# A change to a kernel

A Trainium2 kernel in raw Bass. Each change is traced through the code before it is run; then its result is given, and at the end why.

## The inputs

From the reference program:

~~~python
D_MODEL = 2048
BATCH = 1
SEQ = 512
DEPTH = 1
DEC_BATCH = 8
DEC_SEQ = 1
PAST_LEN = 2048
PAGE_SIZE = 128
N_HEADS = 16
N_KV_HEADS = 2
HEAD_DIM = 64
GROUP = N_HEADS // N_KV_HEADS
ATTN_WIDTH = N_HEADS * HEAD_DIM
KV_WIDTH = N_KV_HEADS * HEAD_DIM
WINDOW = 128
BLOCK = WINDOW
ROPE_THETA = 10000.0
CONV_WIDTH = D_MODEL // 2
CONV_K = 3
D_FF = 5632
PLE_DIM = 256
RMS_EPS = 1e-6
IN_COLS = ATTN_WIDTH + 2 * KV_WIDTH + 3 * CONV_WIDTH + 2 * D_MODEL
kernel_name = "hybrid_swa_sink_shortconv_convffn_step"
_drawn_inputs = setup_inputs
def setup_inputs(seed: int = 0) -> dict:
    key = jax.random.key(seed)
    ks = jax.random.split(key, 26)
    f32 = jnp.float32
    def nrm(k, shape, scale=1.0):
        return jax.random.normal(k, shape, f32) * scale
    def gain(k):
        return 1.0 + 0.05 * jax.random.normal(k, (DEPTH, D_MODEL), f32)
    return {
        "x_prompt": nrm(ks[0], (BATCH, SEQ, D_MODEL)),
        "x_sample": nrm(ks[1], (DEC_BATCH, DEC_SEQ, D_MODEL)),
        "state_attn_k": nrm(ks[2], (DEPTH, DEC_BATCH, WINDOW, N_KV_HEADS, HEAD_DIM)),
        "state_attn_v": nrm(ks[3], (DEPTH, DEC_BATCH, WINDOW, N_KV_HEADS, HEAD_DIM)),
        "state_conv": nrm(ks[4], (DEPTH, DEC_BATCH, CONV_K - 1, CONV_WIDTH)),
        "state_ffn_conv": nrm(ks[5], (DEPTH, DEC_BATCH, CONV_K - 1, D_FF)),
        "p_prompt": nrm(ks[6], (DEPTH, BATCH, SEQ, PLE_DIM)),
        "p_sample": nrm(ks[7], (DEPTH, DEC_BATCH, DEC_SEQ, PLE_DIM)),
        "norm_mix_pre": gain(ks[8]),
        "norm_mix_post": gain(ks[9]),
        "norm_ffn_pre": gain(ks[10]),
        "norm_ffn_post": gain(ks[11]),
        "w_in": nrm(ks[12], (DEPTH, D_MODEL, IN_COLS), D_MODEL ** -0.5),
        "attn_sinks": nrm(ks[13], (DEPTH, N_HEADS), 0.5),
        "conv_w": nrm(ks[14], (DEPTH, CONV_K, CONV_WIDTH), CONV_K ** -0.5),
        "w_attn_branch": nrm(ks[15], (DEPTH, ATTN_WIDTH, D_MODEL), ATTN_WIDTH ** -0.5),
        "w_conv_branch": nrm(ks[16], (DEPTH, CONV_WIDTH, D_MODEL), CONV_WIDTH ** -0.5),
        "b_gate": nrm(ks[17], (DEPTH, 2, D_MODEL), 0.02),
        "w_o": nrm(ks[18], (DEPTH, D_MODEL, D_MODEL), D_MODEL ** -0.5),
        "w_ffn_up": nrm(ks[19], (DEPTH, D_MODEL, 2 * D_FF), D_MODEL ** -0.5),
        "ffn_conv_w": nrm(ks[20], (DEPTH, CONV_K, D_FF), CONV_K ** -0.5),
        "ffn_conv_b": nrm(ks[21], (DEPTH, D_FF), 0.02),
        "w_ffn_down": nrm(ks[22], (DEPTH, D_FF, D_MODEL), D_FF ** -0.5),
        "w_ple": nrm(ks[23], (DEPTH, PLE_DIM, D_MODEL), PLE_DIM ** -0.5),
        "w_ple_gate": nrm(ks[24], (DEPTH, D_MODEL, D_MODEL), D_MODEL ** -0.5),
    }
def setup_inputs(seed=0):
    import zlib
    import numpy as np
    out = dict(_drawn_inputs(seed))
    spreads = {}
    factors = {'attn_sinks': 8.0, 'b_gate': 8.0, 'ffn_conv_b': 5.062}
    for name, (base, spread) in spreads.items():
        noise = np.random.default_rng([zlib.crc32(name.encode()), seed]).standard_normal(out[name].shape)
        drawn = base * np.exp(spread * noise) if base else spread * noise
        out[name] = __import__('jax').numpy.asarray(drawn.astype(out[name].dtype))
    for name, factor in factors.items():
        out[name] = (out[name] * factor).astype(out[name].dtype)
    return out
~~~

## The kernel

This version passes the check below. Parts that the changes do not touch are left out, as marked.

~~~python
from contextlib import ExitStack
import concourse.bass as bass
from concourse import mybir
import numpy as np
P = 128
D = 2048
KD = D // P
TP, TS = 512, 8
T = TP + TS
HALF = T // 2
HD, NH, NKV, GRP = 64, 16, 2, 8
KA = NH * HD // P
FF = 5632
KF = FF // P
PLE = 256
KP = PLE // P
BLK = 128
NB = TP // BLK
EPS = 1e-6
SCALE = HD ** -0.5
KH = 8
U_Q, U_CONV, U_SIG = 2, 6, 18
U_BR = 32
U_AT = U_BR + KD // 2
U_O = U_AT + KD // 2
U_UP = U_O + KD // 2
U_DOWN = U_UP + KF
DOWN_NK = (8, 8, 6)
U_GATE = U_DOWN + 8 * 3
U_END = U_GATE + KD // 2
SETS = ((0, U_BR, 8), (U_O, 8, 8), (U_UP, KF, 8),
        (U_DOWN, 8, 8), (U_DOWN + 8, 8, 8), (U_DOWN + 16, 8, 6), (U_GATE, 8, 8))
NBR = 2 * KD
PLAIN = (0, U_UP, U_GATE)
CONV_H = 14 * U_BR + 7 * (U_AT - U_BR)
BR_H = 14 * U_BR + 7 * (U_O - U_BR)
PLE_H = BR_H + 14 * (U_UP - U_O)
NPH = 8
R_CONV = U_BR + 1
R_O = R_CONV + KD // 2
R_PLE = R_O + KD // 2
NR = R_PLE + 1 + U_END - U_UP
def kind(u):
    return "g" if u < U_Q or u >= U_SIG else "q" if u < U_CONV else "CuB"[(u - U_CONV) % 3]
def gate_of(u):
    return u if u < U_Q else u - U_SIG + U_Q
ATT = {U_CONV + 7: 0, U_CONV + 10: 1, **{U_SIG + n: n + 2 for n in range(14)}}
# ... lines 48 to 53 stand in the diff
def gates_of(u):
    m = 2 * (u - U_BR)
    first = [m - 1] if u > U_BR and u != U_AT else []
    late = [LATE_GATES[u]] if u in LATE_GATES else []
    return first + late + ([m] if u not in (U_AT - 1, U_O) else [])
GATES = [m for u in range(U_BR, U_O + 1) for m in gates_of(u)]
GATE_AT = {m: p for p, m in enumerate(GATES)}
TURN = {u + 1: n for u, n in ATT.items() if u != LAST}
STORING = [u for u in range(U_BR) if kind(u) in "qgB"]
def stores_before(u):
    return sum(w < u and w % 2 == u % 2 for w in STORING)
def h_of(u, j, h=0):
    if u < U_BR:
        return 14 * u + 2 * j + h
    if u < U_O:
        return 14 * U_BR + 7 * (u - U_BR) + j
    return BR_H + 14 * (u - U_O) + 2 * j + h + (NPH if u >= U_UP else 0)
def r_of(u):
    if u < U_BR:
        return u + 1
    if u < U_O:
        return R_CONV + (u - U_BR) // 2
    return R_O + u - U_O + (1 if u >= U_UP else 0)
def unit_of(r):
    if r < R_CONV:
        return r - 1
    if r < R_O:
        return U_BR + 2 * (r - R_CONV) + 1
    return U_O + r - R_O - (1 if r > R_PLE else 0)
C_MIXPRE, C_MIXPOST, C_FFNPRE, C_FFNPOST = 0, KD, 2 * KD, 3 * KD
C_CONVW = 4 * KD
C_BGATE = C_CONVW + 3 * KA
C_FCONVW = C_BGATE + 2 * KD
C_FCONVB = C_FCONVW + 3 * KF
NCHAN = C_FCONVB + KF
def build(nc, sstream, x_in, p_in, chan_in, sinkp_in, sinks_in, cstate_in, fstate_in,
# ... lines 90 to 93 left out
    with ExitStack() as ctx:
# ... lines 95 to 100 left out
        def at(name, shape, offset, dt=f32):
# ... lines 102 to 110 left out
        def sub(name, shape, dt=f32):
            t_ = at(name, shape, o[0], dt)
            o[0] += -(-int(np.prod(shape[1:])) // 8) * 32
# ... lines 114 to 146 left out
        kT_sb = sub("kT_sb", [P, BLK + T])
        v_tok = sub("v_tok", [P, NB + 1, P])
# ... lines 149 to 167 left out
        SR = 3 * 32 + GRP
        k_cache = sub("k_cache", [P, TS, BLK])
        v_cache = sub("v_cache", [P, TS, P])
        ss_sb = sub("ss_sb", [SR, TS // 2, BLK])
# ... lines 172 to 178 left out
        q_blk = [sub(f"q_blk{i}", [P, 2, BLK]) for i in range(2)]
        before = sub("before", [P, BLK])
        half_of = sub("half_of", [P, 2, BLK])
        s_sb = sub("s_sb", [P, 4, BLK])
        pT_sb = sub("pT_sb", [P, 2, 4, BLK])
        aw = sub("aw", [P, 2, T])
# ... lines 185 to 225 left out
        SPAN = 87
# ... lines 227 to 247 left out
        pair = [ctx.enter_context(nc.psum_tensor(f"pair{i}", [P, 2, 512], f32)) for i in range(4)]
        bank = [pair[2][:, 0, :], pair[2][:, 1, :], pair[3][:, 0, :], pair[3][:, 1, :]]
        def keys_of(g, j):
            return bank[g].rearrange("p (v j s) -> p v j s", v=2, j=2)[:, :, j, :]
# ... lines 252 to 255 left out
        def both(i):
            return pair[i][:, :, 0:HALF]
# ... lines 258 to 273 left out
        def earlier(u, s=None):
# ... lines 275 to 309 left out
        PLE_S = len(SPLIT)
# ... lines 311 to 355 left out
        def halves(s, h):
            kh = SETS[s][2] // 2
            return slice(h * kh, (h + 1) * kh)
# ... lines 359 to 373 left out
        def sem(name):
            return ctx.enter_context(nc.semaphore(name))
# ... lines 376 to 396 left out
        pool_set = sem("pool_set")
# ... lines 398 to 403 left out
        v_stored = sem("v_stored")
# ... lines 405 to 427 left out
        a_rdy = sem("a_rdy")
# ... lines 429 to 491 left out
        def rows_merged(eng, rows):
            eng.wait_ge(merged_ready, rows)
        block = ctx.enter_context(nc.Block())
        @block.sync
        def _(sp):
# ... lines 497 to 513 left out
            def kv_piece(q, a, b, done):
                c = slice(a % KH * P, (a % KH + b - a) * P)
# ... lines 516 to 591 left out
            sp.wait_ge(a_rdy, 16)
# ... lines 593 to 753 left out
        def _(pe):
            def quarter_of(k):
                return s_raw[0][k // KH], s_raw[0][2 + k // KH], slice(k % KH * P, (k % KH + 1) * P)
            def x_half(k, h):
                return raw4[:, 2 * (k // KH) + h, k % KH, :]
            def square_sum():
                pe.wait_ge(sq_added, KD - 1)
                for h in range(2):
                    mm = pe.matmul(pair[1][:, h, 0:HALF], ones[:, :],
                                   sqacc1[:, h * HALF:(h + 1) * HALF], start=True, stop=True)
                mm.then_inc(sum_ready, 1)
            pe.wait_ge(pool_set, 1)
            for n in range(9):
                pe.matmul(pair[0][:, 0, 0:P], ones[:, :], ones[:, :], start=True, stop=True)
            for k in range(KD):
# ... lines 769 to 771 left out
                for n, w in enumerate(quarter_of(k)[:2]):
# ... lines 773 to 776 left out
                    for h in range(2):
                        mm = pe.matmul(pair[2 + n][:, h, 0:HALF], w[:, quarter_of(k)[2]], x_half(k, h),
                                       start=k == 0, stop=k == KD - 1, skip_group_check=True)
                mm.then_inc(kv_used, 1)
            def v_turn():
                pe.wait_ge(scaled, 4)
                for b in range(NB):
                    pe.transpose(bank[2][:, b * P:(b + 1) * P], vT_sb[:, b * P:(b + 1) * P],
                                 ident[:, :])
                pe.transpose(bank[3][0:TS, 0:P], vT_sb[:, TP:T], ident[:, :]).then_inc(v_turned, 1)
            def sample_scores():
                pe.wait_ge(qs_rdy, KA)
                pe.wait_ge(k_placed, 1)
                pe.wait_ge(kc_in, 48)
                for g in range(NKV):
                    for n in range(TS):
                        r = 32 * (2 * g + n % 2)
                        mm = pe.matmul(bank[2 * g][r:r + GRP, (n // 2) * P:(n // 2 + 1) * P],
                                       q_s[HD * g:HD * g + HD, :, n],
                                       k_cache[HD * g:HD * g + HD, n, :], start=True, stop=True)
                    mm.then_inc(sample_pe, 1)
            def sample_turn():
                pe.wait_ge(sample_dve, 3)
                for n in range(TS // 2):
                    mm = pe.transpose(bank[1][:, n * SR:(n + 1) * SR], ss_sb[:, n, :],
                                      ident[0:SR, 0:SR])
                mm.then_inc(sample_pe, 1)
            def sample_values():
                pe.wait_ge(sample_dve, 4)
                for g in range(NKV):
                    for n in range(TS):
                        r = 32 * (2 * g + n % 2)
                        mm = pe.matmul(bank[0][HD * g:HD * g + HD, n * TS:(n + 1) * TS],
                                       v_cache[:, n, HD * g:HD * g + HD], pTs_sb[:, n // 2, r:r + GRP],
                                       start=True, stop=True)
                mm.then_inc(sample_pe, 1)
            def scores(n):
                blk, w = step_of(n)
                pe.wait_ge(q_in[n % 2], 16 * (n // 2 + 1))
                if n == 0:
# ... lines 817 to 829 stand in the diff
                for h in range(4):
                    mm = pe.transpose(bank[3][:, h * BLK:(h + 1) * BLK], s_sb[:, h, :], ident[:, :])
                mm.then_inc(pT_ready, 1)
            def values(n):
                blk = step_of(n)[0]
# ... lines 835 to 846 stand in the diff
                    return {0: v_turn}
                if u == U_CONV + 3:
                    return {0: sample_scores}
                if u == U_CONV + 4:
                    return {0: sample_turn, 3: sample_values}
                here = {}
                if u in TURN or u in ATT:
                    here[-1] = lambda: (scores(ATT[u]) if u in ATT else None,
                                        values(TURN[u]) if u in TURN else None)
                if u in ATT:
                    here[4] = lambda: turn(ATT[u])
                if u == LAST:
                    here[5] = lambda: values(ATT[u])
                return here
            banks = [(0, 0), (0, 1), (1, 0), (1, 1)]
            def bank_of(j, parity):
                a, b = banks[(parity, 3, parity, 2, parity, 3, parity)[j]]
                return pair[a][:, b, 0:HALF]
            def banks_free(s, u, j, parity):
                copies = 1 - earlier(u, s)
                if j == 0 and not (isinstance(u, int) and u < 2):
                    pe.wait_ge(c21_out, u - 1)
                if j == 1 and not (isinstance(u, int) and u == 0):
                    pe.wait_ge(c12_out, u)
                if j == 2:
                    pe.wait_ge(r1_out, u + copies)
                if j == 3 and not (isinstance(u, int) and u == 0):
                    pe.wait_ge(c11_out, u)
                if j == 4:
                    pe.wait_ge(r2_out, u + copies)
                if j == 5:
                    pe.wait_ge(r5_out, u + copies)
                if j == 6:
                    pe.wait_ge(c22_out, u + 1)
                if isinstance(u, int) and u - 1 in PLAIN and j == 3:
# ... lines 882 to 884 left out
            def x_sum(n):
# ... lines 886 to 888 left out
                for h in range(2):
                    mm = pe.matmul(pair[2][:, h, 0:HALF], ones[:, :],
                                   sq_x[n % 7][:, h * HALF:(h + 1) * HALF],
                                   start=n == 0, stop=False, skip_group_check=True)
                mm.then_inc(xsq_summed, 1)
            def rest_of_sum():
                pe.wait_ge(sq_added, KD - 1 + KD - 7)
                for h in range(2):
                    mm = pe.matmul(pair[2][:, h, 0:HALF], ones[:, :],
                                   sq_sum[:, h * HALF:(h + 1) * HALF],
                                   start=False, stop=True, skip_group_check=True)
                mm.then_inc(sum_ready, 1)
            def plain_unit(s, also={}):
# ... lines 902 to 911 left out
                for k in range(nk * 2):
# ... lines 913 to 921 left out
                    for row, n, h in blocks(k):
# ... lines 923 to 927 left out
                        mm = pe.matmul(pair[a][:, b, 0:HALF],
                                       s_raw[r % 2][2 * n + k // KH][:, row % KH * P:(row % KH + 1) * P], src,
                                       start=row == 0, stop=row == nk * 2 - 1, skip_group_check=True)
                    if k >= 2:
                        mm.then_inc(v_used, 1)
                    if k in also:
                        also[k]()
            def split_plain_unit():
                pe.wait_ge(root_rdy, 1)
                for k in range(KD):
# ... lines 938 to 946 left out
                    for (wt, r), (n, h, b) in order:
                        mm = pe.matmul(pair[h][:, b, 0:HALF],
# ... lines 949 to 951 left out
                                       stop=k == KD - 1 and r is x_lo, skip_group_check=True)
                        if k == KD - 1 and r is x_lo and (n, h) == (0, 0):
                            mm.then_inc(v_used, 1)
                    if k >= 3:
                        mm.then_inc(v_used, 1)
            def raw_product(s, u, j, parity):
# ... lines 958 to 963 left out
                for h in range(2):
# ... lines 965 to 981 left out
                    for kk in range(kh):
# ... lines 983 to 985 left out
                        mm = pe.matmul(out, w[:, kk * P:kk * P + P], src[:, k, :],
                                       start=j in (0, 1, 3) and k == 0, stop=k == nk - 1,
                                       skip_group_check=True)
                    mm.then_inc(v_used, 1)
# ... lines 990 to 1002 left out
            def split_product(s, u, j, parity, weights):
# ... lines 1004 to 1008 left out
                for h in range(2):
# ... lines 1010 to 1012 left out
                    for kk in range(kh):
                        k = h * kh + kk
                        for n, (wt, r) in enumerate(((v_hi, hi), (v_hi, lo), (v_lo, hi))):
                            mm = pe.matmul(out, wt[:, slot, kk * P:kk * P + P], r[:, k, :],
                                           start=j in (0, 1, 3) and k == 0 and n == 0,
                                           stop=k == nk - 1 and n == 2,
                                           skip_group_check=True)
                    mm.then_inc(v_used, 1)
# ... lines 1021 to 1038 left out
            def half_sums(phase):
                pe.wait_ge(sq_h_added, added_squares(phase, 31))
                pe.matmul(pair[2][:, 1, 0:HALF], ones[:, :], sq_acc[:, 1, :],
                          start=True, stop=True).then_inc(half_rdy, 1)
                pe.matmul(pair[2][:, 0, 0:HALF], ones[:, :], sq_acc[:, 0, :],
                          start=True, stop=False)
            def last_square(phase):
                pe.wait_ge(sq_h_rdy, 32 * phase + 32)
                pe.matmul(pair[2][:, 0, 0:HALF], ones[:, :], sq_h[:, 1, :],
                          start=False, stop=True).then_inc(half_rdy, 1)
            def token_sums(h, squares, first, last):
                for b, t in enumerate(SPANS):
                    mm = pe.matmul(pair[2][0:SPAN, h, 504 + b:505 + b], squares[:, t:t + SPAN], ones[:, 0:1],
                                   start=first and b == 0, stop=last, skip_group_check=True)
                if last:
                    mm.then_inc(half_rdy, 1)
            def spread(h):
                pe.wait_ge(inverted, 2 - h)
                for b, t in enumerate(SPANS):
                    mm = pe.matmul(pair[2][:, h, t:t + SPAN],
                                   inv[0:SPAN, 3 * h + b:3 * h + b + 1].to_broadcast([SPAN, P]),
                                   spread_id[0:SPAN, 0:SPAN], start=True, stop=True, skip_group_check=True)
                mm.then_inc(half_rdy, 1)
            def ple_tile(t):
# ... lines 1063 to 1075 left out
                for kk in range(KP):
                    w = slice((2 * (t % 2) + kk) * P, (2 * (t % 2) + kk + 1) * P)
                    for n, (wt, r) in enumerate(((v_hi, p_hi), (v_hi, p_lo), (v_lo, p_hi))):
                        for h in range(2):
                            mm = pe.matmul(pair[acc][:, h, 0:HALF], wt[:, (PLE_S + i) % 4, w],
                                           r[:, kk, h * HALF:(h + 1) * HALF],
                                           start=kk == 0 and n == 0, stop=kk == KP - 1 and n == 2)
                mm.then_inc(v_used if t % 2 else ple_done, 1)
# ... lines 1084 to 1087 left out
            def branch_unit(u):
                hi, lo = (cf_hi, cf_lo) if u < U_AT else (af_hi, af_lo)
                for j in range(7):
# ... lines 1091 to 1096 left out
                    for k in range(KC):
                        for i, (wt, r) in enumerate(((v_hi, hi[j]), (v_hi, lo[j]), (v_lo, hi[j]))):
                            mm = pe.matmul(out, wt[:, n % 4, k * P:k * P + P], r[:, k, :],
                                           start=j in (0, 1, 3) and k == 0 and i == 0,
                                           stop=k == KC - 1 and i == 2, skip_group_check=True)
                    mm.then_inc(v_used, 1)
# ... lines 1103 to 1113 left out
            for s in range(2, S_GATE + 1):
                if s == S_GATE:
# ... lines 1116 to 1118 left out
                    for n in range(2):
                        pe.matmul(pair[3][:, 1, 0:HALF], ones[:, :], chan[:, 0:HALF], start=True, stop=True)
# ... lines 1121 to 1124 left out
                    pe.matmul(pair[3][:, 1, 0:HALF], ones[:, :], chan[:, 0:HALF], start=True, stop=True)
# ... lines 1126 to 1128 left out
        def _(act):
            def warm(func, n):
                nc.scalar.activation(table_out[:, n:n + 1], chan[:, 0:1], func)
            def root(n):
                act.wait_ge(sum_ready, n + 1)
                act.wait_ge(pool_set, 2)
                nc.scalar.activation(two(rstd[:, :]), both(2 if n else 1), ACT.Sqrt, scale=1.0 / D,
                                     bias=eps).then_inc(root_rdy, 1)
            def half_root(phase, h):
                if phase == 0:
                    act.wait_ge(half_rdy, 2 - h)
                    nc.scalar.activation(rstd[:, h * HALF:(h + 1) * HALF], pair[2][:, h, 0:HALF], ACT.Sqrt,
# ... lines 1141 to 1143 left out
                nc.scalar.activation(inv[0:SPAN, 3 * h:3 * h + 3], pair[2][0:SPAN, h, 504:507], ACT.Sqrt,
# ... lines 1145 to 1162 left out
            act.wait_ge(pool_set, 1)
# ... lines 1164 to 1221 left out
            def copied(u, j, dst, done):
                act.wait_ge(v_used, h_of(u, j, 1) + 1)
                a, b = ((0, u % 2), (1, 1), (0, u % 2))[j]
                nc.scalar.activation(dst, pair[a][:, b, 0:HALF], ACT.Copy).then_inc(done, 1)
            def fourth(u, dst):
                act.wait_ge(v_used, h_of(u, 6, 1) + 1)
                nc.scalar.activation(dst, pair[0][:, u % 2, 0:HALF], ACT.Copy).then_inc(c21_out, 1)
# ... lines 1229 to 1271 left out
            def plain_unit(s, d11, d12, d22, d21):
# ... lines 1273 to 1283 left out
                for dst, (a, b), done in ((d11, (3, 0) if u else (0, 1), c11_out), (d12, (1, 1), c12_out),
# ... lines 1285 to 1287 left out
                    nc.scalar.activation(dst, pair[a][:, b, 0:HALF], ACT.Copy).then_inc(done, 1)
# ... lines 1289 to 1329 left out
            def y_square(u, m):
# ... lines 1331 to 1336 left out
                if u == U_UP - 1 and m == 3:
                    act.wait_ge(v_used, h_of(u, 6, 1) + 1)
                    src = pair[0][:, u % 2, 0:HALF]
# ... lines 1340 to 1364 left out
                return evac
            def p_high():
                act.wait_ge(p_ready, 16)
                for k in range(KP):
                    nc.scalar.activation(p_hi[:, k, :], p_raw[:, k, :], ACT.Copy).then_inc(p_split_hi, 1)
            def wo_evac(u, i):
                y_evac(True, True)(u, i)
                if u == U_UP - 1 and i == 7:
                    p_high()
            def sigmoid_g(u, n):
                if u == 0:
                    act.wait_ge(scaled, n + 1)
                for e in ((c11_out, c12_out), (c22_out, c21_out))[n]:
                    act.wait_ge(e, u + 1)
                i = gate_of(u)
                act.wait_ge(bias_half, 1)
                nc.scalar.activation(d_h[u % 2][:, n, :], d_h[u % 2][:, n, :], ACT.Tanh, scale=0.5,
                                     bias=chan[:, C_BGATE + KD * n + i:C_BGATE + KD * n + i + 1])\
                  .then_inc(gate_rdy, 1)
            def exponentials(n):
                act.wait_ge(m_ready, n + 1)
                if n:
                    act.wait_ge(pT_ready, n)
                for h in range(4):
                    nc.scalar.activation(s_sb[:, h, :], current(h // 2)[:, h % 2, :], ACT.Exp, scale=SCALE,
                                         bias=small[:, 1, h:h + 1],
                                         accum_out=small[:, 3, h:h + 1])
                nc.scalar.activation(small[:, 4, 0:4], small[:, 2, 0:4], ACT.Exp)\
                  .then_inc(e_ready, 1)
            def attention_out(n):
                blk, w = step_of(n)
                if blk == 0:
                    act.wait_ge(as_rdy, 1)
                    if w:
                        act.wait_ge(af_stored, 32 * w)
                    nc.scalar.activation(aw[:, :, TP:T], as_st[:, 2 * w:2 * w + 2, :], ACT.Copy)
                act.wait_ge(pv_ready, n + 1)
                nc.scalar.activation(aw[:, :, blk * BLK:(blk + 1) * BLK],
                                     bank[2][:, 0:256].rearrange("p (v s) -> p v s", v=2),
                                     ACT.Copy).then_inc(a_rdy, 1)
            def conv_first(m):
                for n in range(2):
                    act.wait_ge(z_rdy, 2 * m + n + 1)
                    if m:
                        act.wait_ge(cf_stored, 16 * m)
                    c = C_CONVW + 2 * KA + 2 * m + n
                    nc.scalar.activation(cv[n][:, 0:TP], d_h[(U_CONV + 3 * m + 1) % 2][:, n, 0:TP],
                                         ACT.Copy, scale=chan[:, c:c + 1]).then_inc(conv_tap, 1)
            def sample_scaled():
                act.wait_ge(sample_pe, 2)
                act.wait_ge(pool_set, 5)
                for r in (64, 96):
                    nc.scalar.activation(ss_sb[r:r + GRP, :, :],
                                         bank[2][r:r + GRP, :].rearrange("p (n s) -> p n s", n=TS // 2),
                                         ACT.Copy, scale=SCALE).then_inc(sample_act, 1)
            def sample_exp():
                act.wait_ge(sample_dve, 2)
                nc.scalar.activation(ss_sb[:, :, :], ss_sb[:, :, :], ACT.Exp).then_inc(sample_act, 1)
                nc.scalar.activation(small[0:SR, 2, 0:4], small[0:SR, 1, 0:4], ACT.Exp)\
                  .then_inc(sample_act, 1)
            def h_evac(u, i):
                d, k = d_h[u % 2], kind(u)
                late = 7 if u == 1 else 0
                if i == 0 and 1 < u < U_CONV + 3:
                    fourth(u - 1, d_h[(u - 1) % 2][:, 1, 0:HALF])
                if u and kind(u - 1) == "g" and i - late in (0, 1):
                    sigmoid_g(u - 1, i - late)
                if i == (0 if is_first(u) else 1):
                    if stores_before(u):
                        act.wait_ge(h_stored[u % 2], 16 * stores_before(u))
                    if k == "B":
                        act.wait_ge(z_rdy, 2 * ((u - U_CONV) // 3) + 2)
                    if U_CONV + 3 <= u <= U_SIG + 1 and kind(u - 2) == "u":
                        act.wait_ge(cv_rdy, 2 * ((u - 2 - U_CONV) // 3) + 1)
                    copied(u, 0, d[:, 0, 0:HALF], r1_out)
                if i == 3:
# ... lines 1441 to 1644 left out
            def last_sigmoids():
# ... lines 1646 to 1651 left out
                nc.scalar.activation(d[:, 1, 0:HALF], pair[0][:, u % 2, 0:HALF], ACT.Sigmoid)\
# ... lines 1653 to 1655 left out
        def _(dve):
# ... lines 1657 to 1705 left out
                dve.tensor_tensor(x_tile(k), x_tile(k), two(rstd[:, :]), ALU.mult).then_inc(h_rdy, 1)
            def states():
                dve.wait_ge(tab_ready, 16 * 7)
                for nb, wcol, state, dst in ((KA, C_CONVW, cst_sb, cs_s), (KF, C_FCONVW, fst_sb, fs_s)):
                    if nb == KF:
                        dve.wait_ge(state_done, 1)
                    for j, o_ in ((0, dst), (1, cst_tmp)):
                        st.done(dve.tensor_tensor(
                            o_[:, 0:nb, :], state[:, :, :, j],
                            chan[:, wcol + nb * j:wcol + nb * (j + 1)].unsqueeze(2)
                            .to_broadcast([P, nb, TS]), ALU.mult))
                    st.wait()
                    dve.tensor_tensor(dst[:, 0:nb, :], dst[:, 0:nb, :], cst_tmp[:, 0:nb, :],
                                      ALU.add).then_inc(state_done, 1)
            def kv_evac(n):
                dve.wait_ge(kv_used, KD)
                dve.tensor_tensor(two((k_in, vT_sb)[n][:, :]), both(2 + n), two(rstd[:, :]), ALU.mult)\
                   .then_inc(scaled, 1)
            def sine(r):
                dve.wait_ge(rope_in[r % 2], 64 * (r // 2 + 1))
                if r == 0:
                    dve.wait_ge(tab_ready, 16 * 7)
                dve.tensor_tensor(rope_s[r % 2][:, :], rope_s[r % 2][:, :], sin[:, :], ALU.mult)\
                   .then_inc(rope_mul, 1)
            def cosine(r):
                src = d_h[(U_Q + r // 2) % 2][:, r % 2, :] if r < KA else k_in[:, :]
                dve.wait_ge(rope_in[r % 2], 64 * (r // 2 + 1))
                dve.tensor_tensor(src, src, cos[:, :], ALU.mult).then_inc(rope_mul, 1)
            def turn_q(r):
                src = d_h[(U_Q + r // 2) % 2][:, r % 2, :] if r < KA else k_in[:, :]
                dst = src if r < KA else kT_sb[:, BLK:BLK + T]
                dve.wait_ge(rope_mul, 2 * r + 2)
                dve.tensor_tensor(dst, src, rope_s[r % 2][:, :], ALU.add).then_inc(rope_done, 1)
            def q_sample(r):
                dve.wait_ge(rope_done, r + 1)
# ... lines 1741 to 1748 stand in the diff
                dve.tensor_copy(k_cache[:, :, 0], kT_sb[:, BLK + TP:BLK + T]).then_inc(k_placed, 1)
            sm = small[0:SR, :, 0:TS // 2]
            def per_row(col):
                return sm[:, col, :].unsqueeze(2).to_broadcast([SR, TS // 2, BLK])
            def sample_max():
                dve.wait_ge(sample_pe, 1)
                dve.wait_ge(pool_set, 5)
                for r in (0, 32):
                    st.done(dve.tensor_scalar(ss_sb[r:r + GRP, :, :],
                                              bank[0][r:r + GRP, :].rearrange("p (n s) -> p n s", n=TS // 2),
                                              SCALE, None, ALU.mult))
                st.wait()
                dve.wait_ge(sample_act, 2)
                st.done(dve.tensor_reduce(sm[:, 0, :], ss_sb[:, :, :], AX.X, ALU.max))
            def sample_shift():
                st.wait()
                st.done(dve.tensor_scalar(sm[:, 0, :], sm[:, 0, :], sinks[0:SR, :], None, ALU.max))
                st.wait()
                dve.tensor_scalar(sm[:, 1, :], sm[:, 0, :], -1.0, sinks[0:SR, :], ALU.mult, ALU.add)\
                   .then_inc(sample_dve, 1)
                dve.tensor_tensor(ss_sb[:, :, :], ss_sb[:, :, :], per_row(0), ALU.subtract)\
                   .then_inc(sample_dve, 1)
            def sample_prob():
                dve.wait_ge(sample_act, 4)
                st.done(dve.tensor_reduce(sm[:, 3, :], ss_sb[:, :, :], AX.X, ALU.add))
                st.wait()
                st.done(dve.tensor_tensor(sm[:, 3, :], sm[:, 3, :], sm[:, 2, :], ALU.add))
                st.wait()
                st.done(dve.reciprocal(sm[:, 4, :], sm[:, 3, :]))
                st.wait()
                dve.tensor_tensor(ss_sb[:, :, :], ss_sb[:, :, :], per_row(4), ALU.mult)\
                   .then_inc(sample_dve, 1)
            def sample_turned():
                dve.wait_ge(sample_pe, 3)
                dve.tensor_copy(pTs_sb[:, :, :],
                                bank[1][:, 0:TS // 2 * SR].rearrange("p (a b) -> p a b", a=TS // 2))\
                   .then_inc(sample_dve, 1)
            def sample_out():
                dve.wait_ge(sample_pe, 4)
                dve.tensor_copy(as_st[:, :, :],
                                bank[0][:, 0:TS * GRP].rearrange("p (n t) -> p t n", n=TS))\
                   .then_inc(as_rdy, 1)
            def wrap(n, g):
# ... lines 1792 to 1794 left out
                here = before[:, :].unsqueeze(1).to_broadcast([P, 2, BLK])
                data = previous(g) if first_key(n) == 0 else here
                dve.copy_predicated(current(g), here.bitcast(mybir.dt.uint32), data).then_inc(wrapped, 1)
            def shifts(n):
                w = step_of(n)[1]
                sk = sinkp[:, 4 * w:4 * w + 4]
                for g in range(NKV):
# ... lines 1802 to 1811 left out
            def probabilities(n):
# ... lines 1813 to 1818 left out
                dve.tensor_tensor(s_sb[:, :, :], s_sb[:, :, :],
                                  small[:, 5, 0:4].unsqueeze(2).to_broadcast([P, 4, BLK]),
                                  ALU.mult).then_inc(prob_ready, 1)
            def turned(n):
# ... lines 1823 to 1825 left out
                for j in range(2):
                    dve.tensor_tensor(pT_sb[:, j, :, :], bank[3].rearrange("p (h s) -> p h s", h=4),
                                      half_of[:, j, :].unsqueeze(1).to_broadcast([P, 4, BLK]),
# ... lines 1829 to 1883 left out
            def attention_form(w, j):
                to = last_forms if w == 3 else cv_forms
                b11, b12, b21, b22 = aw[:, 0, 0:HALF], aw[:, 0, HALF:T], aw[:, 1, 0:HALF], aw[:, 1, HALF:T]
                if j == 1:
                    dve.wait_ge(a_rdy, 4 * w + 4)
# ... lines 1889 to 1999 left out
            def x_bank(u):
                return pair[0][:, u % 2, 0:HALF]
            y_bank, z_bank = pair[1][:, 0, 0:HALF], pair[1][:, 1, 0:HALF]
# ... lines 2003 to 2471 left out
            def last_x():
# ... lines 2473 to 2478 left out
                def half_product(k, h):
                    row = y_sb[:, k, h * HALF:(h + 1) * HALF]
                    return dve.scalar_tensor_tensor(out=row, in0=row, scalar=gain(k),
                                                    in1=pair[2][:, h, 0:HALF], op0=ALU.mult, op1=ALU.mult)
# ... lines 2483 to 2639 left out
            dve.wait_ge(pool_set, 7)
# ... lines 2641 to 2705 left out
        def _(pool):
            pool.memset(ones[:, :], 1.0).then_inc(pool_set, 1)
            pool.memset(eps, EPS).then_inc(pool_set, 1)
            pool.memset(kT_sb[:, 0:BLK], 0.0).then_inc(pool_set, 1)
            pool.memset(v_tok[:, 0, :], 0.0).then_inc(pool_set, 1)
# ... lines 2711 to 2725 left out
            def first_part(u):
                w, h = max(u - 2, U_BR - 1), u % 2
                c = slice(h * 4 * P, (h + 1) * 4 * P)
                pool.wait_ge(v_lo_rdy, s_of(w, 1, h) + 1)
                pool.wait_ge(s2_done, sums_of(w, h))
                pool.dma_start(s_one[:, c], sstream[r_of(u), 2, :, c]).then_inc(s1_pair[h], 16)
            def second_part(u):
                h = u % 2
                c = slice(h * 4 * P, (h + 1) * 4 * P)
                pool.wait_ge(s1_pair[h], 32 * ((u - U_BR) // 2) + 16)
                pool.dma_start(s_one[:, c], sstream[r_of(u), 3, :, c], accum_op=ALU.add).then_inc(s1_pair[h], 16)
            def half_turn(r):
                u = U_Q + r // 2
                if r < KA:
                    for n in ((c11_out, c12_out), (c22_out, c21_out))[r % 2]:
                        pool.wait_ge(n, u + 1)
                    src = d_h[u % 2][:, r % 2, :]
                else:
                    src = k_in
                if r >= 2:
                    pool.wait_ge(rope_done, r - 1)
                for to, of in ((0, 32), (32, 0), (64, 96), (96, 64)):
                    pool.dma_start(rope_s[r % 2][to:to + 32, :], src[of:of + 32, :])\
                        .then_inc(rope_in[r % 2], 16)
            add_first_sum(2)
            for u in range(U_Q, U_CONV):
                add_first_sum(u + 1)
                if u == U_Q:
                    pool.wait_ge(h_rdy, KD)
                    pool.wait_ge(scaled, 4)
                    pool.memset(sq_acc[:, :, :], 0.0).then_inc(sq_h_added, 1)
                    pool.dma_start(vT_out, vT_sb[:, TP - BLK:T]).then_inc(tail_out, 16)
                half_turn(2 * (u - U_Q))
                half_turn(2 * (u - U_Q) + 1)
            add_first_sum(U_CONV + 1)
            half_turn(KA)
            add_first_sum(U_CONV + 2)
            pool.wait_ge(rope_done, KA + 1)
# ... lines 2764 to 2770 stand in the diff
            pool.dma_start(v_cache[0:1, :, :], v_new[:, :]).then_inc(kc_in, 16)
            pool.memset(ss_sb[:, :, :], 0.0).then_inc(pool_set, 1)
            add_first_sum(U_CONV + 4)
            add_first_sum(U_CONV + 5)
            pool.wait_ge(as_rdy, 1)
            def q_load(n):
                blk, w = step_of(n)
                pool.dma_start(q_blk[n % 2][:, :, :],
                               q_scr[:, 2 * w:2 * w + 2, blk * BLK:(blk + 1) * BLK])\
                    .then_inc(q_in[n % 2], 16)
            for i in range(2):
                pool.wait_ge(h_stored[i], 16 * stores_before(U_CONV + i))
            pool.dma_start(before[:, :], mask_in[:, 0, :]).then_inc(mask_ready, 16)
            pool.dma_start(half_of[:, :, :], mask_in[:, 1:3, :]).then_inc(mask_ready, 16)
            q_load(0)
            q_load(1)
            for n in range(16):
                if n + 2 < 16:
                    pool.wait_ge(sc_ready, 2 * n + 2)
                    q_load(n + 2)
                if n == 2:
                    add_first_sum(U_SIG + 1)
                if n == 14:
                    first_part(U_BR)
                    first_part(U_BR + 1)
                    second_part(U_BR)
                    second_part(U_BR + 1)
                if n % 4 == 3:
                    w = n // 4
                    if w == 3:
                        first_part(U_BR + 2)
                        second_part(U_BR + 2)
                        first_part(U_BR + 3)
                        second_part(U_BR + 3)
                    pool.wait_ge(af_rdy, 4 * w + 4)
                    pool.dma_start(af_scr[0:4, :, w, :].rearrange("n p t -> p n t"),
                                   aw.rearrange("p r (h t) -> p (r h) t", h=2)).then_inc(af_stored, 16)
# ... lines 2808 to 2820 left out
            for z in fzb:
                pool.memset(z[:, 0:2], 0.0).then_inc(pool_set, 1)
# ... lines 2823 to 2828 left out
def kernel(**inputs):
    import concourse.bacc as bacc
    from concourse.bass_utils import run_bass_kernel_spmd
    v = {n: np.asarray(a) for n, a in inputs.items()}
    f = np.float32
    pairs = np.concatenate([np.r_[HD * t:HD * t + HD, HD * (t + GRP):HD * (t + GRP) + HD]
                            for t in range(GRP)])
    w_in, up, down = v["w_in"][0], v["w_ffn_up"][0], v["w_ffn_down"][0]
    qw, kvw = w_in[:, 0:NH * HD], w_in[:, NH * HD:NH * HD + 2 * P]
    c0 = NH * HD + 2 * P
    cw = KA * P
    def quads(w1, w2, k1, k2):
        nk, nt = len(k1), w1.shape[1] // P
        out = np.zeros((nt, 4, P, KH * P), f)
        for n, (w, k) in enumerate(((w1, k1), (w1, k2), (w2, k1), (w2, k2))):
            rows = np.concatenate([w[P * b:P * b + P] for b in k])
            out[:, n, :, :nk * P] = (rows.reshape(nk, P, nt, P).transpose(2, 1, 0, 3)
# ... lines 2846 to 2859 left out
    conv = np.stack([pairs_of(w_in[:, c0 + o:c0 + o + cw]) for o in (cw, 2 * cw, 0)], 1)
    sparts = [quads(kvw[:, 0:P], kvw[:, P:2 * P], lower, upper), gates[0:U_Q], pairs_of(qw[:, pairs]),
              conv.reshape(-1, 4, P, KH * P), gates[U_Q:],
              conv_pairs(v["w_conv_branch"][0]), conv_pairs(v["w_attn_branch"][0][pairs]),
              pairs_of(v["w_o"][0]), ple, quads(up[:, :FF], up[:, FF:], lower, upper)]
    for c, nk in enumerate(DOWN_NK):
        sparts.append(quads(tiles(down, 0), tiles(down, 1), range(16 * c, 16 * c + nk),
                            range(16 * c + nk, 16 * c + 2 * nk)))
    sparts.append(pairs_of(v["w_ple_gate"][0]))
    sstream = np.concatenate(sparts)
    def fmajor(a):
        return a.T.reshape(a.shape[1] // P, P, a.shape[0]).transpose(1, 0, 2)
    def cols(a):
        return a.reshape(a.shape[0], -1, P).transpose(2, 0, 1).reshape(P, -1)
    x = fmajor(np.concatenate([v["x_prompt"][0], v["x_sample"][:, 0]]))
    p = fmajor(np.concatenate([v["p_prompt"][0, 0], v["p_sample"][0, :, 0]]))
    chan = np.concatenate([cols(v["norm_mix_pre"]), cols(v["norm_mix_post"]),
                           cols(v["norm_ffn_pre"]), cols(v["norm_ffn_post"]),
                           cols(v["conv_w"][0]), cols(v["b_gate"][0]),
                           cols(v["ffn_conv_w"][0]), cols(v["ffn_conv_b"])], 1)
    sk = v["attn_sinks"][0].reshape(NKV, 4, 2)
    sinkp = np.broadcast_to(sk.transpose(1, 0, 2).reshape(1, NH), (P, NH))
    sinks = np.zeros((P, 1), f)
    for quadrant in range(4):
        g0 = GRP * (quadrant // 2)
        sinks[32 * quadrant:32 * quadrant + GRP, 0] = v["attn_sinks"][0][g0:g0 + GRP]
    def state(a, k):
        return a.reshape(TS, 2, k, P).transpose(3, 2, 0, 1)
    ks = v["state_attn_k"][0].reshape(TS, BLK, P)
    vs = v["state_attn_v"][0].reshape(TS, BLK, P)
    eye = np.eye(P, dtype=f)
    inv = (f(10000.0) ** (-np.arange(HD // 2, dtype=f) / f(HD // 2))).astype(f)
    pos = np.concatenate([np.arange(TP), np.full(TS, 2048)]).astype(f)
    ang = (pos[None, :] * inv[:, None]).astype(f)
# ... lines 2894 to 2900 stand in the diff
        kcache=ks[:, 1:].transpose(2, 0, 1), vcache=vs[:, 1:].transpose(1, 0, 2),
        kstate=ks[:, 1:], vstate=vs[:, 1:],
        cst1=v["state_conv"][0][:, 1], fst1=v["state_ffn_conv"][0][:, 1],
        ident=eye, rots=rots, mask=mask.astype(f))
    outs = dict(y=(KD, P, T), kT=(P, BLK + TS), vT=(P, BLK + TS), ctail=(P, KA, TS + 2),
                ftail=(P, KF, TS + 2), kold=(TS, BLK - 1, P), vold=(TS, BLK - 1, P),
                cold=(TS, KA * P), fold=(TS, FF))
    nc = bacc.Bacc("TRN2", target_bir_lowering=False, num_devices=1)
    arrays, args = {}, []
    for name, a in feeds.items():
        arrays[f"in_{name}"] = np.ascontiguousarray(a)
        args.append(nc.dram_tensor(f"in_{name}", list(a.shape), mybir.dt.from_np(a.dtype),
                                   kind="ExternalInput").ap())
    for name, shape in outs.items():
        args.append(nc.dram_tensor(f"out_{name}", list(shape), mybir.dt.float32,
                                   kind="ExternalOutput").ap())
    build(nc, *args)
    r = run_bass_kernel_spmd(nc, [arrays], core_ids=[0]).results[0]
    g = {n: np.asarray(r[f"out_{n}"]) for n in outs}
    def tmajor(a):
        return a.transpose(2, 1, 0).reshape(a.shape[2], -1)
    y = g["y"].reshape(D, T).T
    kt, vt = g["kT"].T, g["vT"].T
    ct, ft = tmajor(g["ctail"]), tmajor(g["ftail"])
    def new_state(old, new):
        return np.concatenate([old, new], 1)
    kn, vn = (new_state(o, t[BLK:, None]).reshape(1, TS, BLK, NKV, HD)
              for o, t in ((g["kold"], kt), (g["vold"], vt)))
    cn, fn = (new_state(o[:, None], t[2:, None])[None] for o, t in ((g["cold"], ct), (g["fold"], ft)))
    c = np.ascontiguousarray
    return (c(y[:TP])[None], c(y[TP:])[:, None],
            c(kt[:BLK]).reshape(1, 1, BLK, NKV, HD), c(vt[:BLK]).reshape(1, 1, BLK, NKV, HD),
            c(ct[:2])[None, None], c(ft[:2])[None, None], kn, vn, cn, fn)
~~~

## The check

Each version is built for the chip and then run in the instruction-level simulator with its race detector on. The run must end, and the outputs must be finite and agree with the reference within bounds. A version can fail by a data race, a semaphore race, a deadlock, NaN or inf, wrong values, a read of memory that it has not written, or a refusal by the build. The simulator fills memory that was never written with NaN and refuses most reads of bytes that still belong to an earlier tile.

## Change 1, to the kernel above

~~~diff
--- before.py
+++ after.py
@@ -48,6 +48,11 @@
 LAST = max(ATT)
 def first_key(n):
     return BLK if n % 4 == 0 else 0
+HB64 = BLK // 2
+def window(n, i):
+    if n < 2:
+        return first_key(n), 2 * BLK
+    return max(first_key(n), HB64 * i), BLK + HB64 * (i + 1)
 def step_of(n):
     return n % 4, n // 4
 LATE_GATES = {U_AT + 2: KD - 2, U_AT + 4: KD - 1}
@@ -817,13 +822,14 @@
                     pe.wait_ge(as_rdy, 1)
                 else:
                     pe.wait_ge(e_ready, n)
-                key = first_key(n)
                 for g in range(NKV):
                     for v in range(2):
-                        mm = pe.matmul(bank[g][:, v * 256 + key:(v + 1) * 256],
-                                       q_blk[n % 2][HD * g:HD * g + HD, v, :],
-                                       kT_sb[HD * g:HD * g + HD, blk * BLK + key:(blk + 2) * BLK],
-                                       start=True, stop=True)
+                        for i in range(2):
+                            a, b = window(n, i)
+                            mm = pe.matmul(bank[g][HB64 * i:HB64 * i + HB64, v * 256 + a:v * 256 + b],
+                                           q_blk[n % 2][HD * g:HD * g + HD, v, HB64 * i:HB64 * i + HB64],
+                                           kT_sb[HD * g:HD * g + HD, blk * BLK + a:blk * BLK + b],
+                                           start=True, stop=True)
                     mm.then_inc(sc_ready, 1)
             def turn(n):
                 pe.wait_ge(prob_ready, n + 1)
@@ -835,12 +841,17 @@
                 pe.wait_ge(pT_out, 2 * n + 2)
                 if n:
                     pe.wait_ge(a_rdy, n)
-                j0 = first_key(n) // BLK
+                out = bank[2][:, 0:2 * BLK].rearrange("p (v s) -> p v s", v=2)
                 for g in range(NKV):
-                    for j in range(j0, 2):
-                        mm = pe.matmul(bank[2][HD * g:HD * g + HD, 0:2 * BLK],
-                                       v_tok[:, blk + j, HD * g:HD * g + HD],
-                                       pT_sb[:, j, 2 * g:2 * g + 2, :], start=(j == j0), stop=(j == 1))
+                    pe.matmul(bank[2][HD * g:HD * g + HD, 0:2 * BLK], v_tok[:, blk, HD * g:HD * g + HD],
+                              pT_sb[:, 0, 2 * g:2 * g + 2, :], start=True, stop=False, skip_group_check=True)
+                for i in range(0 if blk else 1, 2):
+                    k = slice(HB64 * i, HB64 * i + HB64)
+                    for g in range(NKV):
+                        mm = pe.matmul(out[HD * g:HD * g + HD, :, k],
+                                       v_tok[k, blk - 1 + 2 * i, HD * g:HD * g + HD],
+                                       pT_sb[k, 1, 2 * g:2 * g + 2, k], start=False, stop=True,
+                                       skip_group_check=True)
                 mm.then_inc(pv_ready, 1)
             def between(u):
                 if u == U_CONV + 1:
@@ -1741,8 +1752,11 @@
                 dve.tensor_copy(q_s[:, r, :], d_h[(U_Q + r // 2) % 2][:, r % 2, TP:T]).then_inc(qs_rdy, 1)
             def v_tokens():
                 dve.wait_ge(v_turned, 1)
-                dve.tensor_copy(v_tok[:, 1:NB + 1, :], bank[2].rearrange("p (b s) -> p b s", b=NB))\
-                   .then_inc(v_stored, 1)
+                dve.wait_ge(pool_set, 4)
+                for i in range(2):
+                    k = slice(HB64 * i, HB64 * i + HB64)
+                    dve.tensor_copy(v_tok[k, i:NB + i, :], bank[2][k, :].rearrange("p (b s) -> p b s", b=NB))\
+                       .then_inc(v_stored, 1)
                 dve.tensor_copy(v_new[:, :], bank[3][0:TS, 0:P]).then_inc(v_stored, 1)
             def place_k():
                 dve.wait_ge(rope_done, KA + 1)
@@ -2764,7 +2778,7 @@
             pool.dma_start(kT_out, kT_sb[:, TP:BLK + T]).then_inc(tail_out, 16)
             pool.dma_start(k_cache[:, :, 1:BLK], kcache_in).then_inc(kc_in, 16)
             add_first_sum(U_CONV + 3)
-            pool.wait_ge(v_stored, 2)
+            pool.wait_ge(v_stored, 3)
             pool.wait_ge(state_done, 2)
             pool.wait_ge(tail_out, 32)
             pool.dma_start(v_cache[1:BLK, :, :], vcache_in).then_inc(kc_in, 16)
@@ -2894,7 +2908,9 @@
     rots = np.stack([np.tile(np.cos(ang), (4, 1)),
                      np.tile(np.concatenate([-np.sin(ang), np.sin(ang)]), (2, 1))]).astype(f)
     qi, ci = np.arange(BLK)[:, None], np.arange(BLK)[None, :]
-    mask = np.stack([np.where(ci > qi, -1e30, 0.0), qi > ci, qi <= ci], 1)
+    low = qi < HB64
+    mask = np.stack([np.where(ci > qi, -1e30, 0.0), np.where(low, qi <= ci, qi > ci),
+                     np.where(low, qi > ci, qi <= ci)], 1)
     feeds = dict(
         sstream=sstream, x=x, p=p, chan=chan, sinkp=sinkp, sinks=sinks,
         cstate=state(v["state_conv"][0], KA), fstate=state(v["state_ffn_conv"][0], KF),
~~~

### Trace

1. Hunks in order.
- `window(n, i)`, `HB64 = 64`: key range per query half.
- `scores`: each matmul splits into two of 64 output partitions in `bank[g]`, columns a..b per `v`; `sc_ready` unchanged.
- `values`: two `start=True` matmuls from slot `blk` and `pT_sb[:, 0]`, then 64-row matmuls from `v_tok[k, blk-1+2i]` and `pT_sb[k, 1]` into `bank[2]`; `pv_ready`.
- `v_tokens`: wait `pool_set` 4; two half-partition copies into `v_tok`; `v_stored` gains one increment.
- Pool: `v_stored` wait 2 to 3.
- Host: mask planes 1 and 2 (`half_of`) mixed by `low`.

2. Windows by hand. Column c below 128 is previous-block key c, column 128+c is current key c. n=0: (128,256) for both halves. n=1: (0,256). n=2: i=0 gives (0,192), i=1 gives (64,256). n=4: (128,192) and (128,256). n=15: as n=2. `wrap` replaces current column c where `before` is nonzero, that is c > q. For q in 0..63 the kept current columns are c ≤ q < 64, inside 128..191; columns 192..255 all have c > q and are overwritten by `copy_predicated`. For q in 64..127 the previous columns used have c > q ≥ 64, inside 64..127. Every used score is computed.

3. Are the skipped columns unwritten when `wrap` reads `previous(g)`? Skipped: partitions 64..127, columns 0..63 of each `v`. Step n=0 writes 128..255 and n=1 writes 0..255 on all partitions, for both banks and both `v`. From n=2 those columns hold earlier finite data: scores, or what another user of the bank left. `if n < 2` closes the unwritten read. The predicate is zero there, so the stale data is not copied.

4. Score matmuls in PSUM. Each has `start=True, stop=True`; outputs start at partition 0 or 64, at most 256 columns. Rows are `HD*g` for both operands, and each g has its own bank, so the two row tiles stay in separate banks. Within one bank only column tiles differ, which the Trainium skill's "PSUM — Partial Sum Buffer" permits on disjoint partitions. `mm.then_inc(sc_ready, 1)` still fires once per g, so `pool.wait_ge(sc_ready, 2 * n + 2)` holds.

5. `v_tok` layout. Block b sits in `bank[2]` columns b·128. i=0: partitions 0..63 of block b go to slot b (0..3). i=1: partitions 64..127 of block b go to slot b+1 (1..4). Slot s therefore holds the low keys of block s and the high keys of block s−1. Slot 0, high half, keeps the zero from `pool.memset(v_tok[:, 0, :], 0.0)`, the fourth `pool_set` increment. The i=0 copy now overwrites the low half of slot 0; `dve.wait_ge(pool_set, 4)` orders it after the memset. Slot 4, low half, is never written; step 7 checks for a read.

6. Masks. Original: plane 1 is `qi > ci`, with partition = key and column = query, paired with j=0 and the previous block. New `half_of[:, 0]`: low keys take `qi <= ci` (current block), high keys take `qi > ci` (previous block); this matches slot `blk`. `half_of[:, 1]`: low keys with key > query (previous block; nonzero only for query < 64), high keys with key ≤ query (current block; nonzero only for query ≥ 64). The diagonal slices `pT_sb[k, 1, .., k]` cover exactly these.

7. `values` indices. i=0: `v_tok[0:64, blk-1]`, low keys of block blk−1. i=1: `v_tok[64:128, blk+1]`, high keys of block blk. blk=0: `range(1, 2)`, slot 1 high only; the first matmul reads slot 0, high half zeros against finite probabilities. blk=1: slots 1, 0 low, 2 high. blk=3: slots 3, 2 low, 4 high. Slot 4 low is not read. The arithmetic agrees with the window.

8. Accumulation bits. The `start=True` matmul for g clears bank[2] on quadrants 2g, 2g+1 and sets bits for columns 0..255 there. g=0 and g=1 use different quadrants, so neither clears the other. The later `start=False` writes land on columns 0..63 and 128..191 (i=0) or 64..127 and 192..255 (i=1), all set, so they add. The strided output `[64, 2, 64]` matches `pT_sb[k, 1, 2g:2g+2, k]`.

9. `v_stored`. Increments are now 1, 2 (halves), 3 (`v_new`). Pool waits 3 before `dma_start(v_cache[0:1, :, :], v_new[:, :])`, matching. Any other wait on `v_stored` is in lines left out. On printed lines, `values` waits `pT_out`, raised by DVE in `turned`, which depends on `scores(0)` waiting `as_rdy`; that follows `sample_values`, `kc_in` 48 in `sample_scores`, and the pool's DMAs issued after `v_stored` 3. `v_tok` is complete before its first read.

10. Row tiles in `values`. For blk=1 (n=1) TensorE issues: two 128-row matmuls; then i=0, g=0 (rows 0..63, output partitions 0..63), i=0, g=1 (rows 0..63, partitions 64..127), i=1, g=0 (rows 64..127, partitions 0..63), i=1, g=1 (rows 64..127, partitions 64..127). All write `bank[2]`. The i=0, g=0 and i=1, g=0 matmuls are different row tiles of one 64×64 tiling, writing the same bank and quadrants 0 and 1; likewise the g=1 pair on quadrants 2 and 3. Is anything between them? No `wait_ge` stands inside either loop, and the only increment is `mm.then_inc(pv_ready, 1)` on the last. The Trainium skill's "TensorE: Matmul & The Clock Gate" states that matmuls on distinct row groups run concurrently, starting a few ns apart, so program order does not separate their writes. The PSUM page states that different row tiles may not access one bank at the same time, that software must synchronise them, and that such a pair in one bank and quadrant raised the collision error at four or more columns; these write 128 columns each. Disjoint columns do not help, since collisions go by bank and quadrant. The printed kernel elsewhere keeps row tiles apart: `bank[g]` in `scores`, `bank[2 * g]` in `sample_scores`. The old `values` used all 128 rows throughout. `skip_group_check=True` adds no wait.

11. First occurrence. n=0 has blk=0 and runs only rows 64..127 after the full-row matmuls, with no pair of opposite row tiles. n=1 is the first with both, and twelve of the sixteen steps repeat it.

12. Weighing. Indices, masks, written bits, semaphore counts and unwritten bytes close (steps 2 to 9); every new operand is fp32 with legal start partitions. The one open fault is step 10: unordered TensorE writes from row tiles 0..63 and 64..127 into the same bank and quadrants of `bank[2]`, with nothing ordering them on any schedule, from `values(1)` on. The forecast is a PSUM bank conflict reported as a data race; a refusal at build is the lesser alternative.

Verdict before the run: it fails with a data race (chance of passing: 30 in 100).

### Result

The version failed with a data race.

~~~text
PsumBankConflict: PSUM bank conflict (core 0): PE WRITE(pair3) and the earlier PE WRITE(pair3) both use PSUM bank 6, partitions 0-31, and nothing orders them: the earlier instruction is PE instruction #2915 and engine PE is only synchronized with PE instructions through #2864. PSUM collision: two Tensor Engine matmuls from different row tiles (stationary operands at SBUF partitions 0 and 64, tiling mode 64x64) write the same PSUM bank quadrant (partitions 0-63 and 0-63) without ordering. The PE array runs different row tiles of one tiling mode concurrently; on trn2 this is NRT error 1004 (PSUM_COLLISION) at 4 or more fp32 columns per matmul and silently wrong sums at 1-2 columns.
Prior Instruction I-5268 :  PE Matmult out=[dt.float32@pair3_set:[[1024, 64], [128, 2], [1, 64]]] in=[dt.float32@pT_sb_144_set+512:[[1024, 64], [128, 2], [1, 64]], dt.float32@v_tok_115_set:[[640, 64], [1, 64]]] start_tensor_calc=False stop_tensor_calc=True tile_size=(64, 64) tile_position=(0, 0) 
Current Instruction I-5270 :  PE Matmult out=[dt.float32@pair3_set+64:[[1024, 64], [128, 2], [1, 64]]] in=[dt.float32@pT_sb_144_set+66112:[[1024, 64], [128, 2], [1, 64]], dt.float32@v_tok_115_set+41216:[[640, 64], [1, 64]]] start_tensor_calc=False stop_tensor_calc=True tile_size=(64, 64) tile_position=(64, 0) 
~~~

## Trying a fix

Step 10 found it: PE instruction #2915 is the `i=0`, `g=0` matmul of `values(1)`, and I-5270 is its `i=1` partner, both writing `bank[2]`. A repair must make the second row tile wait for the first's completion; a PE semaphore wait keeps the layout.

~~~diff
--- before.py
+++ after.py
@@ -408,4 +408,5 @@
         v_turned = sem("v_turned")
         v_stored = sem("v_stored")
+        low_summed = sem("low_summed")
         state_done = sem("state_done")
         k_placed = sem("k_placed")
@@ -848,4 +849,6 @@
                 for i in range(0 if blk else 1, 2):
                     k = slice(HB64 * i, HB64 * i + HB64)
+                    if blk and i:
+                        pe.wait_ge(low_summed, n - n // 4)
                     for g in range(NKV):
                         mm = pe.matmul(out[HD * g:HD * g + HD, :, k],
@@ -853,4 +856,6 @@
                                        pT_sb[k, 1, 2 * g:2 * g + 2, k], start=False, stop=True,
                                        skip_group_check=True)
+                    if i == 0:
+                        mm.then_inc(low_summed, 1)
                 mm.then_inc(pv_ready, 1)
             def between(u):
~~~

The last `i=0` matmul raises a new semaphore, and the first `i=1` matmul waits for it, so both lower-row writes are complete. Steps with `blk` nonzero number `n - n // 4` up to step `n`: 1, 2, 3, then 4 at `n=5`, 12 at `n=15`. The next step already waits on `a_rdy`. The remaining risks are a fault hidden behind the first one, in left-out readers of `v_tok` or in later steps, and the semaphore total. Chance of passing: 88 in 100.

The patched version passed the check.

The pass in the simulator confirms the cause and the count `n - n // 4`. The patched version was not run on a chip. The wait is not the only repair, as the try's "must" says: row tiles that write separate PSUM banks would not collide either. The patch cures the fault: the second row tile starts only after the first has completed, and no check is touched. It gives up the overlap of the two row tiles in the steps with `blk` nonzero. The wait also covers the `i=0`, `g=1` matmul, which the `i=1`, `g=0` matmul did not need, since their quadrants differ.

## Why change 1 failed

The deciding rule comes from the message and from the Trainium skill's "PSUM — Partial Sum Buffer": different row tiles of one tiling mode may not write one bank and quadrant without ordering, whatever the columns. The old `values` used all 128 rows, so it had one row tile.

A chip would be harmed too: that page reports error 1004 at four or more columns, and these matmuls write 128 (not run on a chip).

The trace in hindsight. The forecast was right, and by the true cause. Step 10 decided it, and step 11 placed its first occurrence. Step 12's doubt about a refusal at build is settled: the build accepted the kernel. Step 9 rested partly on a left-out line (the `pT_out` increment in `turned`), and step 3 on the unprinted `previous` and `current`. The patched version keeps those lines and passes, which supports both steps in the simulator only.

To carry over. When matmuls of one tiling mode take their stationary operands from different row tiles, as the pieces of a split 128-row matmul do, check that they never write the same PSUM bank and quadrant without a wait on the earlier one's completion between them; disjoint columns and program order do not separate them.
